# A change to a kernel

A Trainium2 kernel in raw Bass. Each change is traced through the code before it is run; then its result is given, and at the end why.

## The inputs

From the reference program:

~~~python
D_MODEL = 2048
BATCH = 1
SEQ = 256
DEPTH = 2
CHUNK = 64
N_MIXERS = 2
N_A = (DEPTH + N_MIXERS - 1) // N_MIXERS
N_B = DEPTH // N_MIXERS
NORM_EPS = 1e-6
SGU_BLOCK = 128
SGU_WIDTH = 2 * D_MODEL
SGU_GROUPS = 16
SGU_GROUP_DIM = SGU_WIDTH // SGU_GROUPS
MLA_HEADS = 16
Q_LORA_RANK = 448
KV_LORA_RANK = 512
QK_NOPE_DIM = 128
QK_ROPE_DIM = 64
V_HEAD_DIM = 128
MLA_WIDTH = MLA_HEADS * V_HEAD_DIM
ROPE_THETA = 10000.0
Q_BLOCK = 128
N_MIXERS_2 = 3
HEAD_DIM = 64
ROPE_DIM = HEAD_DIM // 4
ROPE_THETA_2 = 500000.0
NORM_EPS_2 = 1e-5
A_HEADS = D_MODEL // HEAD_DIM
A_KV_HEADS = A_HEADS // 8
A_GROUP = A_HEADS // A_KV_HEADS
A_WIDTH = A_HEADS * HEAD_DIM
A_KV_WIDTH = A_KV_HEADS * HEAD_DIM
A_IN = 2 * A_WIDTH + 2 * A_KV_WIDTH
A_WINDOW = 128
A_QBLOCK = 128
B_HEADS = D_MODEL // HEAD_DIM
B_KV_GROUPS = 4
B_GROUP = B_HEADS // B_KV_GROUPS
B_WIDTH = B_HEADS * HEAD_DIM
B_KV_WIDTH = B_KV_GROUPS * HEAD_DIM
B_N_BRANCH = 3
CMP_BLOCK = 32
CMP_STRIDE = 16
SLC_BLOCK = 64
def setup_inputs(seed=0):
    out = dict(first_inputs(seed))
    for name, value in second_inputs(seed + 1).items():
        if name != "x":
            out[name + "_2"] = value
    return out
def setup_inputs(seed=0):
    import zlib
    import numpy as np
    out = dict(_drawn_inputs(seed))
    spreads = {}
    factors = {'ada_b': 2.928,
     'sgu_norm_g': 5.804,
     'sgu_b_s': 4.799,
     'mla_q_norm_g': 8.0,
     'mla_kv_norm_g': 3.65,
     'norm_w_2': 8.0,
     'final_norm_w_2': 7.806,
     'a_sinks_2': 4.903,
     'b_cmp_k_pos_2': 8.0,
     'b_cmp_v_pos_2': 16.032}
    for name, (base, spread) in spreads.items():
        noise = np.random.default_rng([zlib.crc32(name.encode()), seed]).standard_normal(out[name].shape)
        drawn = base * np.exp(spread * noise) if base else spread * noise
        out[name] = __import__('jax').numpy.asarray(drawn.astype(out[name].dtype))
    for name, factor in factors.items():
        out[name] = (out[name] * factor).astype(out[name].dtype)
    return out
~~~

## The kernel

This version passes the check below. Parts that the changes do not touch are left out, as marked.

~~~python
from contextlib import ExitStack
import numpy as np
import concourse.bass as bass
from concourse import mybir
from concourse.alu_op_type import AluOpType as ALU
F32 = mybir.dt.float32
F32R = mybir.dt.float32r
I32 = mybir.dt.int32
ACT = mybir.ActivationFunctionType
AX = mybir.AxisListType.X
ds = bass.ds
P = 128
S = 256
TB = S // P
D = 2048
KT = D // P
NB = 512
# ... lines 18 to 24 stand in the diff
SGU_W = 2 * D
SGU_G = 16
# ... lines 27 to 32 left out
QL_P = QL // 4
HPP = 2
HD = 64
NKV = 4
# ... lines 37 to 40 left out
NCMP = (S - 32) // 16 + 1
CL, CS, CH = 32, 16, 256
ADA_C = 512
ADA_N = D // ADA_C
NEG = -1e30
# ... lines 46 to 60 left out
def shape_constants():
    q, k = np.arange(P)[:, None], np.arange(P)[None, :]
    f = np.float32
    add = lambda ok: np.where(ok, 0.0, NEG).astype(f)
    zero = np.zeros((P, P), f)
    chunk = add(k // 64 <= q // 64)
# ... lines 67 to 73 left out
    last = np.arange(NCMP) * CS + CL - 1
# ... lines 75 to 85 left out
def build(nc, T, stages=STAGES):
    es = ExitStack()
    with es:
        def sb(name, cols, dt=F32):
            return es.enter_context(nc.sbuf_tensor(name, [P, cols], dt))
        def sem(name):
            return es.enter_context(nc.semaphore(name))
        def sb_both(name, cols):
            at = -(-nc.sbuf_base // 32) * 32
            plain = sb(name, cols)
            return plain, nc.alloc_sbuf_tensor_at(name + "_r", [P, cols], F32R, offset=at)
        reg_a, reg_a_r = sb_both("reg_a", 2 * TB * D)
# ... lines 98 to 103 stand in the diff
        vec_sb = sb("vec_sb", VEC_N)
        small = sb("small", 640)
        ps = es.enter_context(nc.psum_tensor("ps", [P, 8, NB], F32))
        x_sb = reg_a[:, 0:TB * D].rearrange("p (t n) -> p t n", t=TB)
        y_sb = reg_a[:, TB * D:].rearrange("p (t n) -> p t n", t=TB)
        v_sb = reg_a[:, :].rearrange("p (t n) -> p t n", t=TB)
        x_sgu = reg_h[:, 0:TB * D].rearrange("p (t n) -> p t n", t=TB)
# ... lines 111 to 121 stand in the diff
        split_ring = reg_w_r[:, :].rearrange("p (r e k n) -> p r e k n", r=RING, e=2, k=SPLIT_KT)
# ... lines 123 to 129 stand in the diff
        def vec(name, lo=0, n=None):
            at, w = VEC_AT[name]
            return vec_sb[:, at + lo:at + lo + (w - lo if n is None else n)]
# ... lines 133 to 207 left out
        hidT = [ap.rearrange("p (k n) -> p k n", k=2)
                for ap in (cols(reg_c, 10240, 120), sb("hidden_v", 120)[:, :])]
        k_dup = [tn(cols(reg_c, 5120 + m * 1024, 1024)) for m in range(2)]
# ... lines 211 to 217 stand in the diff
        red = sm(TB * RD)
# ... lines 219 to 234 left out
        w_full = [sem(f"w_full{s}") for s in range(RING)]
        raw_full = [sem(f"raw_full{s}") for s in range(RING)]
        hi_done = sem("hi_done")
# ... lines 238 to 244 stand in the diff
        ada_full = [sem(f"ada_full{j}") for j in range(4)]
# ... lines 246 to 248 left out
        cols_done = sem("cols_done")
# ... lines 250 to 259 stand in the diff
        ms_done = sem("ms_done")
# ... lines 261 to 263 left out
        xT_free = [sem("xT_free0"), sem("xT_free1")]
# ... lines 265 to 272 left out
        y_done = sem("y_done")
# ... lines 274 to 280 stand in the diff
        cT_act = sem("cT_act")
# ... lines 282 to 304 left out
        class Mixer:
            def __init__(self, name, branches):
# ... lines 307 to 317 left out
                self.scores = sem(f"{name}_scores")
# ... lines 319 to 342 left out
        cmp_pv = sem("cmp_pv")
# ... lines 344 to 364 stand in the diff
            n_chunks = blocks * chunks
# ... lines 366 to 374 left out
        def block_done(name, b):
            return (b + 1) * chunks_per[name] + chunk_base[name]
        def filled(c_base, c):
            return 16 * (c_base // RING + c // RING + 1)
        def filled_at(c_base, c, j):
            if isinstance(c, int):
                return filled(c_base, c + j)
# ... lines 382 to 387 stand in the diff
            sp.dma_start(cst_sb[:, :], T["consts"]).then_inc(consts_in, 16)
            sp.dma_start(vec_sb[:, :], T["vecs"]).then_inc(consts_in, 16)
            sp.dma_start(x_sb, T["x"][0].rearrange("(t p) n -> p t n", p=P)).then_inc(x_in, 16)
            def chunk(c, src, rows=P, slot=None, dst=None):
                sp.wait_ge(w_used, c - RING + 1)
                if dst is None:
                    dst = ring[0:rows, slot, :, 0:src.shape[-1]]
                    src = src.rearrange("(k p) n -> p k n", p=rows)
                sp.dma_start(dst, src).then_inc(w_full[slot], 16)
            def raw_chunk(name, c, src, slot, first=False):
                if not first:
                    sp.wait_ge(lo_done, c + (split_base[name] - RING + 1))
                sp.dma_start(raw_ring[:, slot, :, 0:src.shape[-1]], src.rearrange("(k p) n -> p k n", p=P)
                             ).then_inc(raw_full[slot], 16)
            def stream(name, n0, n1, w, col0, cpb=SCPB, width=NB):
                def body(n):
                    for j in range(cpb):
                        raw_chunk(name, cpb * n + j, w[j * 256:(j + 1) * 256, ds(col0 + n * NB, width)], j % RING)
                if n1 - n0 == 1:
                    body(n0)
# ... lines 408 to 422 stand in the diff
            def ada0_tile(t, us, first=False):
                for u in us:
                    for m in range(2):
                        q = 2 * u + m
                        if not first:
                            sp.wait_ge(ada0_used, 4 * t + q - 3)
# ... lines 429 to 433 left out
            sp.dma_start(pos_i[:, :], T["pos"]).then_inc(pos_in, 16)
            sp.dma_start(sinks, T["a_sinks_2"][0:1, :].to_broadcast([P, NKV * HG])).then_inc(sinks_in, 16)
# ... lines 436 to 438 left out
            def uz_block(n):
                if not (isinstance(n, int) and n == 0):
                    sp.wait_ge(mix_done, n)
                sp.dma_start(w_cur, T["w_s"][:, ds(n * GPB * P, GPB * P)].rearrange("p (g n) -> p g n", g=GPB)
                             ).then_inc(wcur_in, 16)
                for part in range(2):
                    if part:
                        if not (isinstance(n, int) and n == 0):
                            sp.wait_ge(y_done, n)
# ... lines 448 to 456 left out
            if stages >= 2:
                stream("mla_in", 0, 6, T["mla_w_in"][0], 0)
                with sp.Fori(0, 4) as i:
                    for u in range(2):
                        pair = 2 * i + u
                        chunk(chunk_base["mla_heads"] + 2 * pair, T["mla_w_uq"][0][:, ds(pair * HPP * QKD, HPP * QKD)],
                              rows=QL_P, slot=2 * u)
                        chunk(chunk_base["mla_heads"] + 2 * pair + 1,
                              T["mla_w_ukv"][0][:, ds(pair * NB, NB)], slot=2 * u + 1)
                stream("mla_out", 0, 4, T["mla_w_out"][0], 0)
# ... lines 467 to 494 stand in the diff
            for tb in range(TB):
                if stages == 5:
                    sp.wait_ge(out_ready, tb + 1)
                sp.dma_start(T["out"][0][tb * P:(tb + 1) * P, :], (x_sb if stages < 5 else y_sb)[:, tb, :]
                             ).then_inc(out_in, 16)
            sp.wait_ge(out_in, 16 * TB)
        ADA_STAGES = ((0, 2 * D, 1), (1, 0, 0), (1, D, 1), (1, 2 * D, 0))
        @block.gpsimd
        def _(pool):
# ... lines 504 to 514 left out
            def init_acc(half, layer, col):
# ... lines 516 to 519 left out
                pool.dma_start(acc[0:1, :], T["ada_b"][layer:layer + 1, col:col + D]).then_inc(acc_init, 16)
            init_acc(0, 0, 0)
            init_acc(1, 0, D)
            pool.dma_start(gate_g[:, :], T["post_g"][0:1, :].to_broadcast([P, D])).then_inc(postg_in, 16)
# ... lines 524 to 534 left out
            pool.wait_ge(w_used, block_done("sgu_uz", 15))
            pool.dma_start(x_sgu, T["x"][0].rearrange("(t p) n -> p t n", p=P)).then_inc(x_back, 16)
# ... lines 537 to 542 stand in the diff
                               ).then_inc(gain_in, 16)
        N_NORMS = min(stages + 1, 5)
        @block.tensor
# ... lines 546 to 581 stand in the diff
            yT_parts = (parts((yT_hi, yT_hi))[0],
                        lambda k, tb: yT_lo[:, k // 4, k % 4 // 2, k % 2, tb * P:(tb + 1) * P])
            def norm_transpose(idx, kp):
                n = idx * KT // 2 + kp
                if n >= 2:
                    pe.wait_ge(xT_free[kp % 2], n // 2)
                for k in range(2):
                    for tb in range(TB):
                        f = (2 * kp + k) * P
                        mm = pe.matmul(ps[:, 6 + kp % 2, k * S + tb * P:k * S + (tb + 1) * P],
                                       x_sb[:, tb, f:f + P], diag[:, tb, :], start=True, stop=True)
                mm.then_inc(xT_done, 1)
# ... lines 594 to 618 left out
            for bank in range(2):
                pe.wait_ge(xT_free[bank], KT // 4)
# ... lines 621 to 662 left out
            if stages >= 2:
# ... lines 664 to 775 left out
                with pe.Fori(0, 3) as i:
                    for par in range(2):
                        heads(i, par)
# ... lines 779 to 785 stand in the diff
                            pe.wait_ge(proj_free, block_base[name] + 2 * i + max(u - 1, 0))
                            gemm_split(*lhs, 2 * u, name, 2 * SCPB * i + SCPB * u)
                pe.wait_ge(ogc_done, CREDIT["ogc_done"] + 8)
                out_blocks("mla_out", oT_mla)
            def kvz(m):
                name = m.name
                if m.branches == 1:
                    gemm_split(*hT_parts, 0, "a_kvz", 0, norm=2)
                    z_name, z_at = "a_kvz", 1
                else:
                    b0 = block_base["b_kv"]
                    for b in range(4):
                        if b >= 2:
                            pe.wait_ge(proj_free, b0 + b - 1)
                        gemm_split(*hT_parts, 2 * (b % 2), "b_kv", SCPB * b, width=NB if b < 3 else 96,
                                   norm=None if b else 3)
                    z_name, z_at = "b_z", 0
# ... lines 803 to 819 left out
                if m.branches == 2:
                    for c in range(2):
                        if c:
                            pe.wait_ge(c_copied, 1)
                        for g in range(NKV):
                            for tb in range(TB):
                                at = (g % 2) * S + tb * P
                                lo = (c * NKV + g) * P
# ... lines 828 to 830 left out
            def compress_w1(c):
                pe.wait_ge(unfolded, c + 1)
                if c:
                    pe.wait_ge(c_copied, 2)
# ... lines 835 to 841 stand in the diff
                                       start=(k == 0), stop=(k == CL // 2 - 1))
                    if k % 4 == 3:
                        mm.then_inc(w1_used, 1)
            def compress_w2(c):
                pe.wait_ge(gelu_done, c + 1)
# ... lines 847 to 858 left out
            def groups(m):
                name, NU = m.name + "_q", m.units
                b0 = block_base[name]
                is_b = m.branches == 2
                def rows(h):
                    return slice((h % 2) * HD, (h % 2 + 1) * HD)
                def scores(g, u):
# ... lines 866 to 871 left out
                    mm.then_inc(m.scores, 1)
# ... lines 873 to 879 left out
                def pv(g, u):
                    h, br = u % HG, u // HG
                    pe.wait_ge(m.ptc_dve if u % 2 else m.ptc_act, (NU // 2) * g + u // 2 + 2)
                    if h == 0:
                        pe.wait_ge(m.o_read, m.reads * (g + 1) + br + is_b)
                    src = raw[br + is_b]
                    v = lambda tb: src[:, tb, ds(NKV * HD + g * HD, HD)]
                    pt = probT2[u % 2]
                    pe.matmul(ps[:, 6, h * HD:(h + 1) * HD], pt[:, 0:P], v(0), start=True, stop=True)
# ... lines 889 to 909 stand in the diff
                    for bank in range(2):
                        pe.wait_ge((m.ptc_act, m.ptc_dve)[bank], (NU // 2) * g + 1)
                        pe.wait_ge(m.ogc_done, g + 1)
                        for j in range(2):
                            for tb in range(TB):
                                pair = 2 * bank + j
# ... lines 916 to 958 left out
                    for bank in range(2):
                        for j in range(2):
                            for tb in range(TB):
                                pair = 2 * bank + j
                                mm = pe.transpose(ps[:, 4 + bank, j * S + tb * P:j * S + (tb + 1) * P],
# ... lines 964 to 974 stand in the diff
                    compress_w2(1)
# ... lines 976 to 981 left out
                pe.wait_ge(m.ogc_done, NKV + 1)
            for m, idx in ((ma, 2), (mb, 3)):
                if m is not None:
                    norm_start(idx)
                    pe.wait_ge(proj_free, block_base["a_kvz" if idx == 2 else "b_kv"])
                    kvz(m)
# ... lines 988 to 994 stand in the diff
            def norm_stats(idx):
# ... lines 996 to 1014 left out
            def split_chunk(name, c, j):
                g, slot = chunk_base[name], j % RING
                act.wait_ge(raw_full[slot], filled_at(split_base[name], c, j))
                if not (isinstance(c, int) and g + c + j < RING):
                    act.wait_ge(w_used, c + (g + j - RING + 1))
                act.activation(split_ring[:, slot, 0], raw_ring[:, slot], ACT.Copy).then_inc(hi_done, 1)
            def splits(name, c, n=SCPB, more=True, start=LEAD):
                for j in range(start, LEAD + n if more else n):
                    split_chunk(name, c, j)
# ... lines 1024 to 1045 left out
            def v_blocks(i, first=False):
                for u in range(2):
                    splits("sgu_v", 2 * SCPB * i + SCPB * u, start=HT_NEXT if first and not u else LEAD)
                    act.wait_ge(w_used, block_done("sgu_v", 2 * i + u))
# ... lines 1050 to 1171 left out
            def kvz(m):
                if m.branches == 1:
                    splits("a_kvz", 0, start=HT_NEXT)
                    act.wait_ge(w_used, block_done("a_kvz", 0))
                    act.activation(raw[0], ps[:, 0:2, :], ACT.Copy).then_inc(proj_free, 1)
                    z_name, z_at = "a_kvz", 1
                else:
                    for b in range(3):
                        splits("b_kv", SCPB * b, start=LEAD if b else HT_NEXT)
                        act.wait_ge(w_used, block_done("b_kv", b))
# ... lines 1182 to 1188 left out
                    splits("b_kv", 3 * SCPB)
                    act.wait_ge(w_used, block_done("b_kv", 3))
# ... lines 1191 to 1197 stand in the diff
                                   ).then_inc(proj_free, 1)
# ... lines 1199 to 1204 left out
                if m.branches == 2:
                    for c in range(2):
                        act.wait_ge(c_turned, c + 1)
                        for bank in range(2):
                            a = act.activation(kcT[c][:, 2 * bank:2 * bank + 2, :],
                                               ps[:, 6 + bank, :].rearrange("p (g s) -> p g s", g=2), ACT.Copy)
# ... lines 1211 to 1220 stand in the diff
                def q_copy(g):
                    act.wait_ge(w_used, block_done(name, g))
                    act.activation(q_grp, ps[:, 0:2, :], ACT.Copy).then_inc(proj_free, 1)
                def exps(g, u):
                    h, br = u % HG, u // HG
                    act.wait_ge(m.max_done, 2 + NU * g + u + 1)
                    for tb in range(TB):
                        n = tb * HG + h
                        blk = prob4[u % 4][:, tb * P:tb * P + (tb + 1) * P]
# ... lines 1230 to 1236 stand in the diff
                    if is_b:
                        act.wait_ge(cmp_shifted, g + 1)
                        act.activation(p_cmp, p_cmp, ACT.Exp, scale=SCALE2).then_inc(cmp_exp, 1)
# ... lines 1240 to 1245 stand in the diff
                                       ACT.Copy).then_inc(cmp_copied, 1)
                    for u in range(NU):
                        if u % 2 == 0:
                            act.wait_ge(m.pt_done, 4 + NU * g + u + 1)
                            act.wait_ge(m.pv_done, NU * g + u + 1)
                            act.activation(probT2[0], ps[:, 4, 0:SCW], ACT.Copy).then_inc(m.ptc_act, 1)
                        if u == NU - 2 and not last:
# ... lines 1253 to 1258 stand in the diff
                    act.wait_ge(m.ogt_done, 2 * g + 1)
# ... lines 1260 to 1274 stand in the diff
                    hT_copies(idx, ("a_kvz", "b_kv")[idx - 2])
# ... lines 1276 to 1283 stand in the diff
                        splits(name, SCPB * b, more=b < 3 or more_after.get(name, False))
                        if stages > idx + 1:
# ... lines 1286 to 1289 left out
        def _(dve):
# ... lines 1291 to 1302 left out
            def norm_x(idx, eps, final=False):
                dve.wait_ge(ssq_done, idx + 1)
                link(dve.tensor_reduce(rms[:, 0:TB], xsq.rearrange("p (t b) -> p t b", t=TB), AX, ALU.add))
                dve.tensor_scalar(rms[:, 0:TB], rms[:, 0:TB], 1.0 / D, eps, ALU.mult, ALU.add).then_inc(ms_done, 1)
# ... lines 1307 to 1317 left out
            def split_chunk(name, c, j):
                slot = j % RING
                dve.wait_ge(hi_done, c + (split_base[name] + j + 1))
                dve.tensor_tensor(split_ring[:, slot, 1], raw_ring[:, slot], split_ring[:, slot, 0].bitcast(F32),
                                  ALU.subtract).then_inc(lo_done, 1)
            def splits(name, c, n=SCPB, more=True, between=(), start=LEAD):
                between = list(between)
                todo = range(start, LEAD + n if more else n)
                for i, j in enumerate(todo):
                    split_chunk(name, c, j)
                    for _ in range(-(-len(between) // (len(todo) - i))):
                        between.pop(0)()
            def hT_copies(idx, name):
                for kp in range(KT // 2):
                    dve.wait_ge(hT_up, idx * KT // 2 + kp + 1)
                    pair = slice(2 * kp, 2 * kp + 2)
# ... lines 1334 to 1391 left out
            def v_blocks(i, first=False):
                for u in range(2):
                    t = 4 * i + 2 * u
                    splits("sgu_v", 2 * SCPB * i + SCPB * u, start=HT_NEXT if first and not u else LEAD,
                           between=ada_gemv(0, t) + ada_gemv(0, t + 1))
# ... lines 1397 to 1475 left out
            def copy_blocks(name, y):
                n = chunks_per[name]
                for b in range(4):
                    splits(name, n * b, n, more=b < 3 or more_after[name],
                           between=[f for t in range(4) for f in ada_gemv(3, 4 * b + t)] if name == "sgu_out" else ())
# ... lines 1481 to 1508 left out
            if stages >= 2:
# ... lines 1510 to 1567 left out
                def heads(i, par, last=False):
# ... lines 1569 to 1571 left out
                    for h in range(HPP):
# ... lines 1573 to 1575 left out
                        for tb in range(TB):
                            lo, hi = tb * P, tb * P + (tb + 1) * P
# ... lines 1578 to 1625 left out
            def rotation_angles():
                two_pi = 2 * np.pi
                parts, rest = [], two_pi
# ... lines 1629 to 1648 left out
                dve.tensor_scalar(turns, turns, -1.0, float(np.pi / 2), ALU.mult, ALU.add).then_inc(trig_in, 1)
# ... lines 1650 to 1663 left out
            def kvz(m):
                def keys(br):
                    src = raw[br + (m.branches == 2)]
                    dve.wait_ge(proj_free, block_base["a_kvz" if m.branches == 1 else "b_kv"] + br + m.branches)
# ... lines 1668 to 1673 left out
                z_name, z_at = ("a_kvz", 1) if m.branches == 1 else ("b_z", 0)
# ... lines 1675 to 1684 left out
                for b in range(2):
                    splits(z_name, SCPB * (b + z_at))
                for br in range(m.branches):
                    dve.wait_ge(m.k_turned, br + 1)
# ... lines 1689 to 1702 stand in the diff
                for a in range(2):
                    for e in range(2):
                        half, k = slice(e * HD, (e + 1) * HD), slice(a * CS // 2, (a + 1) * CS // 2)
# ... lines 1706 to 1710 left out
            def compressed():
# ... lines 1712 to 1714 left out
                dve.tensor_copy(vcmp[0:NCMP, :], ps[0:NCMP, 5, 0:NKV * HD]).then_inc(cmp_kv, 1)
                dve.wait_ge(cmp_kv, 1)
                link(dve.memset(kcmp_grp, 0.0))
            def groups(m):
                name, NU = m.name + "_q", m.units
                is_b = m.branches == 2
# ... lines 1721 to 1730 left out
                def softmax(g, u, step):
                    h = u % HG
                    dve.wait_ge(m.scores, 1 + NU * g + u + 1)
                    dve.wait_ge(m.pt_done, NU * g + u + 1)
                    take_waits()
                    for tb in range(TB):
                        n = tb * HG + h
                        lo, hi = tb * P, tb * P + (tb + 1) * P
# ... lines 1739 to 1744 left out
                def finish(g, read, step):
# ... lines 1746 to 1766 left out
                    if is_b and read:
                        step(dve.tensor_tensor(o_grp, o_grp, o_tmp, ALU.add))
                    if read == m.reads - 1:
                        dve.tensor_tensor(o_grp, o_grp, z_sb[:, :, ds(g * HW, HW)], ALU.mult).then_inc(m.og_done, 1)
# ... lines 1771 to 1779 stand in the diff
                    if is_b:
                        for e in range(2):
                            half = slice(e * HD, (e + 1) * HD)
# ... lines 1783 to 1791 left out
                    if is_b:
# ... lines 1793 to 1801 left out
                        dve.tensor_tensor(pc, pc, cm.rearrange("p (t h n) -> p t h n", t=TB, n=1)
                                          .to_broadcast([P, TB, HG, NCMP]), ALU.subtract).then_inc(cmp_shifted, 1)
# ... lines 1804 to 1810 left out
                    if is_b:
                        dve.wait_ge(cmp_exp, g + 1)
# ... lines 1813 to 1818 stand in the diff
                            dve.wait_ge(m.pv_done, NU * g + u + 1)
                            dve.tensor_copy(probT2[1], ps[:, 5, 0:SCW]).then_inc(m.ptc_dve, 1)
                        if u + 2 < NU:
# ... lines 1822 to 1827 stand in the diff
                                          .to_broadcast([P, TB, HG]), ALU.add).then_inc(m.sink_in, 1)
# ... lines 1829 to 1839 stand in the diff
                        dve.sem_inc(dve_step, 1)
# ... lines 1841 to 1854 stand in the diff
                name = f"{m.name}_out"
                for b in range(4):
                    splits(name, SCPB * b, more=b < 3 or more_after.get(name, False))
                    dve.wait_ge(w_used, block_done(name, b))
# ... lines 1859 to 1875 left out
def kernel(**inputs):
# ... lines 1877 to 1881 left out
    def columns(v, rows=P):
# ... lines 1883 to 1896 left out
    T = {n: nc.dram_tensor(n, v.shape, mybir.dt.from_np(v.dtype), kind="ExternalInput").ap()
         for n, v in arrays.items()}
    T["out"] = nc.dram_tensor("out", (1, S, D), F32, kind="ExternalOutput").ap()
# ... lines 1900 to 1902 left out
~~~

## The check

Each version is built for the chip and then run in the instruction-level simulator with its race detector on. The run must end, and the outputs must be finite and agree with the reference within bounds. A version can fail by a data race, a semaphore race, a deadlock, NaN or inf, wrong values, a read of memory that it has not written, or a refusal by the build. The simulator fills memory that was never written with NaN and refuses most reads of bytes that still belong to an earlier tile.

## Change 1, to the kernel above

~~~diff
--- before.py
+++ after.py
@@ -18,7 +18,6 @@
 CHUNK_KT = 4
 SPLIT_KT = 2
 RING = 4
-CPB = KT // CHUNK_KT
 SCPB = KT // SPLIT_KT
 LEAD = RING - 1
 HT_NEXT = KT // 2 + 1
@@ -98,6 +97,7 @@
         reg_b, reg_b_r = sb_both("reg_b", 2 * TB * D)
         reg_h, reg_h_r = sb_both("reg_h", 2 * KT * S)
         reg_w, reg_w_r = sb_both("reg_w", RING * CHUNK_KT * NB)
+        gate_g, gate_g_r = sb_both("gate_g", D)
         reg_raw = sb("reg_raw", RING * SPLIT_KT * NB)
         reg_c = sb("reg_c", 10465)
         cst_sb = sb("cst_sb", CONST_N)
@@ -111,11 +111,12 @@
         y_sgu = reg_h[:, TB * D:].rearrange("p (t n) -> p t n", t=TB)
         kts = lambda ap: ap.rearrange("p (k s) -> p k s", s=S)
         hT_hi, hT_lo = kts(reg_h_r[:, 0:KT * S]), kts(reg_h_r[:, KT * S:])
-        hT_lo_f, hT = kts(reg_h[:, KT * S:]), kts(reg_h[:, 0:KT * S])
+        hT_lo_f = kts(reg_h[:, KT * S:])
         yT_hi = kts(reg_b_r[:, :])
         yT_lo = reg_a_r[:, :].rearrange("p (a n j s) -> p n a j s", a=2, j=2, s=S)
         oT_mla = (hT_hi, hT_lo)
-        oT_mix = (kts(reg_b_r[:, 0:KT * S]), hT_lo)
+        oT_hi = kts(reg_b_r[:, 0:KT * S])
+        oT_lo = (kts(gate_g_r[:, :]), hT_lo)
         z_sb = reg_b[:, KT * S:].rearrange("p (t n) -> p t n", t=TB)
         ring = reg_w[:, :].rearrange("p (r k n) -> p r k n", r=RING, k=CHUNK_KT)
         raw_ring = reg_raw[:, :].rearrange("p (r k n) -> p r k n", r=RING, k=SPLIT_KT)
@@ -123,7 +124,6 @@
         ada0_buf = reg_b[:, :].rearrange("p (j n) -> p j n", j=4)
         ada_buf = reg_c[:, 0:4 * ADA_C].rearrange("p (j n) -> p j n", j=4)
         ada_acc = reg_c[:, 2048:6144]
-        gate_g = sb("gate_g", D)
         def cst(name, lo=0, n=None):
             at, w = CONST_AT[name]
             return cst_sb[:, at + lo:at + lo + (w - lo if n is None else n)]
@@ -211,7 +211,7 @@
         kcT = [cols(r_, lo, 1024).rearrange("p (g s) -> p g s", g=NKV) for r_, lo in ((reg_c, 7168), (scr, 768))]
         unfold = [cols(reg_c, 8192 + m * 960, 960).rearrange("p (k g n) -> p k g n", k=CL // 2, g=NKV) for m in range(2)]
         kc_dup = tn(gate_g[:, :])
-        w1_ring = reg_raw[:, :].rearrange("p (r k n) -> p r k n", r=RING, k=4)
+        w1_ring = reg_b[:, 0:4096].rearrange("p (r k n) -> p r k n", r=RING, k=4)
         pos_i = es.enter_context(nc.sbuf_tensor("pos_i", [P, TB], I32))
         pos_f = sm(TB)
         ang = sm(TB * RD)
@@ -238,7 +238,6 @@
         lo_done = sem("lo_done")
         w_used = sem("w_used")
         hT_up = sem("hT_up")
-        hT_whole = sem("hT_whole")
         ada0_full = [sem(f"ada0_full{j}") for j in range(4)]
         ada0_used = sem("ada0_used")
         proj_free = sem("proj_free")
@@ -250,10 +249,8 @@
         aff_ready = sem("aff_ready")
         gate_rows = sem("gate_rows")
         gate_read = sem("gate_read")
-        gate_ready = sem("gate_ready")
         postg_in = sem("postg_in")
         dve_step = sem("dve_step")
-        act_step = sem("act_step")
         x_blk = sem("x_blk")
         out_ready = sem("out_ready")
         ssq_done = sem("ssq_done")
@@ -274,7 +271,6 @@
         yt_done = sem("yt_done")
         yT_up = sem("yT_up")
         yT_done = sem("yT_done")
-        craw_done = sem("craw_done")
         c_ssq = sem("c_ssq")
         c_normed = sem("c_normed")
         cT_turned = sem("cT_turned")
@@ -344,21 +340,19 @@
         c_turned = sem("c_turned")
         c_copied = sem("c_copied")
         unfolded = sem("unfolded")
-        w1_full = [sem(f"w1_full{j}") for j in range(RING)]
+        w1_full = [[sem(f"w1{c}_full{j}") for j in range(RING)] for c in "kv"]
         w1_used = sem("w1_used")
-        hid_done = sem("hid_done")
         gelu_done = sem("gelu_done")
         cmp_w2 = sem("cmp_w2")
         cmp_kv = sem("cmp_kv")
-        gates_done = sem("gates_done")
         ysq_done = sem("ysq_done")
         chunk_base, block_base, chunks_per, split_base, whole_base = {}, {}, {}, {}, {}
         c_at = b_at = s_at = 0
         for name, blocks, chunks, split in (
                 ("sgu_v", 8, SCPB, 1), ("sgu_uz", 16, SCPB, 1), ("sgu_out", 4, 2 * SCPB, 1),
                 ("mla_in", 6, SCPB, 1), ("mla_heads", 16, 1, 0), ("mla_out", 4, SCPB, 1),
-                ("a_kvz", 5, SCPB, 1), ("a_q", 4, CPB, 0), ("a_out", 4, SCPB, 1),
-                ("b_kv", 4, SCPB, 1), ("b_z", 4, SCPB, 1), ("b_q", 4, CPB, 0),
+                ("a_kvz", 5, SCPB, 1), ("a_q", 4, SCPB, 1), ("a_out", 4, SCPB, 1),
+                ("b_kv", 4, SCPB, 1), ("b_z", 4, SCPB, 1), ("b_q", 4, SCPB, 1),
                 ("b_out", 4, SCPB, 1)):
             chunk_base[name], block_base[name], chunks_per[name], split_base[name] = c_at, b_at, chunks, s_at
             whole_base[name] = c_at - s_at
@@ -382,6 +376,15 @@
             return c * 4 + (16 * (c_base // RING + j // RING + 1))
         CREDIT = {"ptc_act": 1, "ptc_dve": 1, "ogc_done": 1, "og_done": 1, "ada_used": ADA_N, "pt_done": 2, "pv_done": 1,
                   "ogt_done": 1}
+        SPLIT_AT = {1: {"start": (0,), "scores": (1,), 0: (2,), 1: (3,), 2: (4,), 4: (5,), "tail": (6, 7)},
+                    2: {"start": (0,), "scores": (1,), 0: (2,), 4: (3,), 8: (4,), 12: (5,), "tail": (6, 7)}}
+        def group_splits(m, g, split_chunk, last, tail_too):
+            def split_at(where):
+                if last or (where == "tail" and not tail_too):
+                    return
+                for i in SPLIT_AT[m.branches].get(where, ()):
+                    split_chunk(f"{m.name}_q", SCPB * (g + 1), 2 + LEAD + i)
+            return split_at
         block = es.enter_context(nc.Block())
         @block.sync
         def _(sp):
@@ -408,15 +411,6 @@
                 else:
                     with sp.Fori(n0, n1) as i:
                         body(i)
-            def stream_whole(name, w, between=None):
-                def body(n):
-                    for j in range(CPB):
-                        chunk(chunk_base[name] + CPB * n + j, w[j * 512:(j + 1) * 512, ds(n * NB, NB)], slot=j)
-                body(0)
-                if between is not None:
-                    between()
-                with sp.Fori(1, 4) as n:
-                    body(n)
             w_in = T["sgu_w_in"][0]
             for j in range(RING):
                 raw_chunk("sgu_v", j, w_in[j * 256:(j + 1) * 256, SGU_W:SGU_W + NB], j, first=True)
@@ -467,28 +461,22 @@
             if stages >= 3:
                 w = T["a_w_in_2"][0]
                 stream("a_kvz", 0, 5, w, D)
-                stream_whole("a_q", w)
+                stream("a_q", 0, 4, w, 0)
                 stream("a_out", 0, 4, T["a_w_out_2"][0], 0)
             if stages >= 4:
                 w = T["b_w_in_2"][0]
                 stream("b_kv", 0, 3, w, D)
                 stream("b_kv", 3, 4, w, D, width=96)
+                sp.wait_ge(w_used, chunk_base["b_kv"])
+                for j in range(RING):
+                    sp.dma_start(w1_ring[:, j], T["b_cmp_k_w1_2"][0][j * 512:(j + 1) * 512, :]
+                                 .rearrange("(k p) n -> p k n", p=P)).then_inc(w1_full[0][j], 16)
                 stream("b_z", 0, 4, w, D + 6 * NKV * HD + 96)
                 w2 = T["b_cmp_k_w2_2"][0].rearrange("(k p) n -> p k n", p=P)
                 for m in range(2):
                     sp.dma_start(w2k[:, :, m * HD:(m + 1) * HD], w2).then_inc(w2_in, 16)
                 sp.dma_start(w2v, T["b_cmp_v_w2_2"][0].rearrange("(k p) n -> p k n", p=P)).then_inc(w2_in, 16)
-                def w1(m, name):
-                    for j in range(RING):
-                        if m:
-                            sp.wait_ge(w1_used, j + 1)
-                        else:
-                            sp.wait_ge(lo_done, split_base["b_out"] - RING + 1 + j)
-                        sp.dma_start(w1_ring[:, j], T[name][0][j * 512:(j + 1) * 512, :]
-                                     .rearrange("(k p) n -> p k n", p=P)).then_inc(w1_full[j], 16)
-                w1(0, "b_cmp_k_w1_2")
-                stream_whole("b_q", w, between=lambda: w1(1, "b_cmp_v_w1_2"))
-                sp.wait_ge(w1_used, 2 * RING)
+                stream("b_q", 0, 4, w, 0)
                 stream("b_out", 0, 4, T["b_w_out_2"][0], 0)
             if stages < 5:
                 sp.wait_ge(*x_final(stages, 3))
@@ -537,6 +525,11 @@
             if stages >= 2:
                 pool.wait_ge(proj_free, block_base["sgu_out"] + 4)
                 pool.dma_start(gate_g[:, :], T["post_g"][1:2, :].to_broadcast([P, D])).then_inc(postg_in, 16)
+            if stages >= 4:
+                for j in range(RING):
+                    pool.wait_ge(w1_used, j + 1)
+                    pool.dma_start(w1_ring[:, j], T["b_cmp_v_w1_2"][0][j * 512:(j + 1) * 512, :]
+                                   .rearrange("(k p) n -> p k n", p=P)).then_inc(w1_full[1][j], 16)
             if stages >= 5:
                 pool.wait_ge(w_used, block_done("b_q", NKV - 1))
                 pool.dma_start(last_gain, T["final_norm_w_2"].rearrange("(a n) -> a n", a=1).to_broadcast([P, D])
@@ -546,36 +539,25 @@
         def _(pe):
             pe.wait_ge(consts_in, 32)
             pe.wait_ge(ones_set, 1)
-            def gemm_k(k, lhs, bank, c_base, c, n_k, width=NB, rows=P):
-                j = k // CHUNK_KT
-                slot = (c_base + c + j) % RING if isinstance(c, int) else j % RING
-                if k % CHUNK_KT == 0:
-                    pe.wait_ge(w_full[slot], filled_at(c_base, c, j))
+            def gemm_k(k, hi, lo, bank, name, c, n_k=KT, width=NB, norm=None):
+                j = k // SPLIT_KT
+                if k % SPLIT_KT == 0:
+                    pe.wait_ge(lo_done, c + (split_base[name] + j + 1))
+                    if norm is not None:
+                        pe.wait_ge(xT_free[j % 2], norm * KT // 4 + j // 2 + 1)
+                w_hi, w_lo = (split_ring[:, j % RING, e, k % SPLIT_KT, 0:width] for e in range(2))
                 for tb in range(TB):
-                    mm = pe.matmul(ps[:, bank + tb, 0:width], lhs[0:rows, k, tb * P:(tb + 1) * P],
-                                   ring[0:rows, slot, k % CHUNK_KT, 0:width], start=(k == 0), stop=(k == n_k - 1))
-                if k % CHUNK_KT == CHUNK_KT - 1:
+                    out = ps[:, bank + tb, 0:width]
+                    pe.matmul(out, hi(k, tb), w_hi, start=(k == 0), stop=False)
+                    pe.matmul(out, hi(k, tb), w_lo, start=False, stop=False)
+                    mm = pe.matmul(out, lo(k, tb), w_hi, start=False, stop=(k == n_k - 1))
+                if k % SPLIT_KT == SPLIT_KT - 1:
                     mm.then_inc(w_used, 1)
-            def gemm(lhs, bank, c_base, c, n_k=KT, width=NB, rows=P):
-                for k in range(n_k):
-                    gemm_k(k, lhs, bank, c_base, c, n_k, width, rows)
+                    if norm is not None and j + 2 < KT // 2:
+                        norm_transpose(norm, j + 2)
             def gemm_split(hi, lo, bank, name, c, n_k=KT, width=NB, norm=None):
                 for k in range(n_k):
-                    j = k // SPLIT_KT
-                    if k % SPLIT_KT == 0:
-                        pe.wait_ge(lo_done, c + (split_base[name] + j + 1))
-                        if norm is not None:
-                            pe.wait_ge(xT_free[j % 2], norm * KT // 4 + j // 2 + 1)
-                    w_hi, w_lo = (split_ring[:, j % RING, e, k % SPLIT_KT, 0:width] for e in range(2))
-                    for tb in range(TB):
-                        out = ps[:, bank + tb, 0:width]
-                        pe.matmul(out, hi(k, tb), w_hi, start=(k == 0), stop=False)
-                        pe.matmul(out, hi(k, tb), w_lo, start=False, stop=False)
-                        mm = pe.matmul(out, lo(k, tb), w_hi, start=False, stop=(k == n_k - 1))
-                    if k % SPLIT_KT == SPLIT_KT - 1:
-                        mm.then_inc(w_used, 1)
-                        if norm is not None and j + 2 < KT // 2:
-                            norm_transpose(norm, j + 2)
+                    gemm_k(k, hi, lo, bank, name, c, n_k, width, norm)
             def parts(pair):
                 return [lambda k, tb, t=t: t[:, k, tb * P:(tb + 1) * P] for t in pair]
             hT_parts = parts((hT_hi, hT_lo))
@@ -779,7 +761,8 @@
                 heads(3, 0)
                 heads(3, 1, last=True)
                 def out_blocks(name, pair):
-                    lhs = parts(pair)
+                    lhs = parts(pair) if len(pair) == 2 else (
+                        parts(pair[:1])[0], lambda k, tb: pair[1 + k // 8][:, k, tb * P:(tb + 1) * P])
                     pe.wait_ge(proj_free, block_base[name])
                     with pe.Fori(0, 2) as i:
                         for u in range(2):
@@ -835,7 +818,7 @@
                 for k in range(CL // 2):
                     j = k // 4
                     if k % 4 == 0:
-                        pe.wait_ge(w1_full[j], 16 * (c + 1))
+                        pe.wait_ge(w1_full[c][j], 16)
                     for hh in range(2):
                         mm = pe.matmul(ps[:, 4 + 2 * c + hh, 0:NKV * NCMP], w1_ring[:, j, k % 4, hh * P:(hh + 1) * P],
                                        unfold[c][:, k, :, :].rearrange("p g n -> p (g n)"),
@@ -889,21 +872,21 @@
                     pe.matmul(ps[:, 7, h * HD:(h + 1) * HD], pt[:, P:2 * P], v(0), start=True, stop=False)
                     pe.matmul(ps[:, 7, h * HD:(h + 1) * HD], pt[:, 2 * P:3 * P], v(1),
                               start=False, stop=True).then_inc(m.pv_done, 1)
-                tail = 4 if is_b else 3
+                tail = 4
                 fill = {"start": 2, "turned": 1, "scores": 1}
-                fill.update({u: 1 for u in range(0, 14, 2)} if is_b else {0: 2, 1: 2, 2: 2, 3: 2, 4: 1})
+                fill.update({u: 1 for u in range(0, 14, 2)} if is_b else {0: 2, 1: 2, 2: 2, 3: 1, 4: 1})
                 if is_b:
                     fill["cmp"] = 1
                 assert tail + sum(fill.values()) == KT
                 def first_queries(g):
                     pe.wait_ge(proj_free, b0 + g)
                     for k in range(tail):
-                        gemm_k(k, hT, 0, whole_base[name], CPB * g, KT)
+                        gemm_k(k, *hT_parts, 0, name, SCPB * g)
                 def group(g, last=False, tail_too=True):
                     k_next = [tail]
                     def next_queries(where):
                         for _ in range(0 if last else fill.get(where, 0)):
-                            gemm_k(k_next[0], hT, 0, whole_base[name], CPB * (g + 1), KT)
+                            gemm_k(k_next[0], *hT_parts, 0, name, SCPB * (g + 1))
                             k_next[0] += 1
                     next_queries("start")
                     pe.wait_ge(m.q_roped, g + 1)
@@ -964,11 +947,9 @@
                                                   o_grp[:, tb, pair * P:(pair + 1) * P], ident)
                         mm.then_inc(m.ogt_done, 1)
                 pe.wait_ge(proj_free, b0)
-                for q in range(4):
-                    pe.wait_ge(hT_whole, 4 * (1 + is_b) - 3 + q)
-                    for k in range(4 * q, 4 * q + 4):
-                        gemm_k(k, hT, 0, whole_base[name], 0, KT)
-                    if is_b and q == 1:
+                for k in range(KT):
+                    gemm_k(k, *hT_parts, 0, name, 0)
+                    if is_b and k == KT // 2 - 1:
                         compress_w1(1)
                         compress_w2(0)
                 if is_b:
@@ -988,7 +969,7 @@
                     if idx == 3:
                         compress_w1(0)
                     groups(m)
-                    out_blocks(f"{m.name}_out", oT_mix)
+                    out_blocks(f"{m.name}_out", (oT_hi, *oT_lo))
         @block.scalar
         def _(act):
             act_n = [0]
@@ -1191,7 +1172,7 @@
                     act.activation(gates, ps[:, 2:4, 0:96], ACT.Sigmoid).then_inc(proj_free, 1)
                     z_name, z_at = "b_z", 0
                 def z_block(b):
-                    splits(z_name, SCPB * (b + z_at), more=b < 3)
+                    splits(z_name, SCPB * (b + z_at))
                     act.wait_ge(w_used, block_done(z_name, b + z_at))
                     bank = 2 * ((b + z_at) % 2)
                     act.activation(z_sb[:, :, b * NB:(b + 1) * NB], ps[:, bank:bank + 2, :], ACT.Silu
@@ -1211,10 +1192,10 @@
                         a.then_inc(c_copied, 1)
                 z_block(2)
                 z_block(3)
-            def compress():
-                for c in range(2):
-                    act.wait_ge(w1_used, (c + 1) * RING)
-                    act.activation(hidT[c], ps[:, 4 + 2 * c:6 + 2 * c, 0:NKV * NCMP], ACT.Gelu_apprx_tanh).then_inc(gelu_done, 1)
+            def gelu(c):
+                act.wait_ge(w1_used, (c + 1) * RING)
+                act.activation(hidT[c], ps[:, 4 + 2 * c:6 + 2 * c, 0:NKV * NCMP], ACT.Gelu_apprx_tanh
+                               ).then_inc(gelu_done, 1)
             def groups(m):
                 name, NU = m.name + "_q", m.units
                 is_b = m.branches == 2
@@ -1230,7 +1211,9 @@
                         a = act.activation(blk, blk, ACT.Exp, bias=nmx2[:, n:n + 1],
                                            accum_out=sums2[br][:, n:n + 1])
                     a.then_inc(m.exp_done, 1)
-                def group(g, last=False):
+                def group(g, last=False, tail_too=True):
+                    split_at = group_splits(m, g, split_chunk, last, tail_too)
+                    split_at("start")
                     act.wait_ge(m.turned, 2 * g + 1)
                     act.activation(qT_grp[:, 0:2, :], ps[:, 4, :].rearrange("p (j s) -> p j s", j=2), ACT.Copy
                                    ).then_inc(m.qT_act, 1)
@@ -1240,6 +1223,7 @@
                     act.wait_ge(m.og_done, g + 1)
                     exps(g, 0)
                     exps(g, 1)
+                    split_at("scores")
                     if is_b:
                         act.wait_ge(cmp_turned, g + 1)
                         act.activation(pT_cmp[0:HG * NCMP], ps[0:HG * NCMP, 7, 0:S].rearrange("p (t n) -> p t n", t=TB),
@@ -1253,6 +1237,8 @@
                             q_copy(g + 1)
                         if u + 2 < NU:
                             exps(g, u + 2)
+                        split_at(u)
+                    split_at("tail")
                     if not is_b:
                         act.wait_ge(m.sink_in, g + 1)
                         act.activation(sink_e, sink_e, ACT.Exp).then_inc(m.sink_exp, 1)
@@ -1260,15 +1246,22 @@
                     for bank in range(2):
                         if bank:
                             act.wait_ge(m.ogt_done, 2 * g + 2)
-                        act.activation(oT_mix[0][:, ds(4 * g + 2 * bank, 2), :],
+                        act.activation(oT_hi[:, ds(4 * g + 2 * bank, 2), :],
                                        ps[:, 4 + bank, :].rearrange("p (j s) -> p j s", j=2), ACT.Copy
                                        ).then_inc(m.ogc_up, 1)
                 act.sem_inc(m.ptc_act, 1)
+                if is_b:
+                    gelu(0)
+                for j in range(LEAD, SCPB + LEAD):
+                    if is_b and j == LEAD + SCPB // 2:
+                        gelu(1)
+                    split_chunk(name, 0, j)
                 q_copy(0)
-                with act.Fori(0, NKV - 1) as g:
+                for j in range(SCPB + LEAD, SCPB + LEAD + 2):
+                    split_chunk(name, 0, j)
+                with act.Fori(0, NKV - 2) as g:
                     group(g)
-                for j in range(LEAD):
-                    split_chunk(f"{m.name}_out", 0, j)
+                group(NKV - 2, tail_too=False)
                 group(NKV - 1, last=True)
             for m, idx in ((ma, 2), (mb, 3)):
                 if m is not None:
@@ -1276,8 +1269,6 @@
                     if idx == 2:
                         rotation_angles()
                     kvz(m)
-                    if idx == 3:
-                        compress()
                     groups(m)
                     name = f"{m.name}_out"
                     for b in range(4):
@@ -1689,14 +1680,9 @@
                     dve.tensor_copy(kT_all[br][:, 2:4, :], ps[:, 5, :].rearrange("p (g s) -> p g s", g=2)
                                     ).then_inc(m.kT_dve, 1)
                 for b in range(2, 4):
-                    splits(z_name, SCPB * (b + z_at), more=b < 3)
+                    splits(z_name, SCPB * (b + z_at))
                     if m.branches == 2:
                         unfold_blocks(b - 2)
-                dve.wait_ge(w_used, block_done(z_name, 3 + z_at))
-                for q in range(4):
-                    k = slice(4 * q, 4 * q + 4)
-                    dve.tensor_tensor(hT[:, k, :], hT_hi[:, k, :].bitcast(F32), hT_lo[:, k, :].bitcast(F32), ALU.add
-                                      ).then_inc(hT_whole, 1)
             def unfold_blocks(c):
                 pos = vec(("pos_k", "pos_v")[c])
                 dve.wait_ge(c_copied, c + 1)
@@ -1771,9 +1757,11 @@
                 def rope_q(g, after):
                     dve.wait_ge(proj_free, b0 + g + 1)
                     rotate(q_grp, HG, after).then_inc(m.q_roped, 1)
-                def group(g, last=False):
+                def group(g, last=False, tail_too=True):
                     k_at[0] = 0
                     step = mark(g)
+                    split_at = group_splits(m, g, split_chunk, last, tail_too)
+                    split_at("start")
                     dve.wait_ge(m.scores, NU * g + 1)
                     for br in range(m.branches):
                         v = dve.tensor_copy(kT_grp[br].rearrange("p (g s) -> p g s", g=1), kT_all[br][:, ds(g, 1), :])
@@ -1813,6 +1801,7 @@
                         step(dve.tensor_reduce(cm, p_cmp.rearrange("p (m n) -> p m n", n=NCMP), AX, ALU.add))
                         step(dve.tensor_scalar(cm, cm, 1e-30, None, ALU.max))
                         finish(g, 0, step)
+                    split_at("scores")
                     for u in range(NU):
                         if u % 2:
                             dve.wait_ge(m.pt_done, 4 + NU * g + u + 1)
@@ -1822,6 +1811,7 @@
                             softmax(g, u + 2, step)
                         if is_b and u == HG:
                             finish(g, 1, step)
+                        split_at(u)
                     if not is_b:
                         dve.wait_ge(m.max_done, 2 + NU * (g + 1))
                         dve.tensor_tensor(t8(sink_e), t8(nmx2), sink_grp.rearrange("p (t h) -> p t h", t=1)
@@ -1829,11 +1819,12 @@
                     if not last:
                         rope_q(g + 1, step)
                     finish(g, m.reads - 1, step)
+                    split_at("tail")
                     for bank in range(2):
                         dve.wait_ge(m.ogc_up, 2 * g + bank + 1)
                         k = ds(4 * g + 2 * bank, 2)
-                        v = dve.tensor_tensor(oT_mix[1][:, k, :], ps[:, 4 + bank, :].rearrange("p (j s) -> p j s", j=2),
-                                              oT_mix[0][:, k, :].bitcast(F32), ALU.subtract)
+                        v = dve.tensor_tensor(oT_lo[isinstance(g, int)][:, k, :], ps[:, 4 + bank, :].rearrange("p (j s) -> p j s", j=2),
+                                              oT_hi[:, k, :].bitcast(F32), ALU.subtract)
                     v.then_inc(m.ogc_done, 1)
                     while k_at[0] < GROUP_STEPS:
                         k_at[0] += 1
@@ -1841,14 +1832,16 @@
                 for what, n in ((m.max_done, 2), (m.pt_done, 4), (m.pv_done, 2), (m.ptc_dve, 1), (m.scores, 1),
                                 (m.ogc_done, 1), (m.o_read, m.reads), (m.og_done, 1)):
                     dve.sem_inc(what, n)
+                splits(name, 0)
                 rope_q(0, None)
                 if is_b:
                     compressed()
+                for j in range(SCPB + LEAD, SCPB + LEAD + 2):
+                    split_chunk(name, 0, j)
                 base[0] = steps[0]
-                with dve.Fori(0, NKV - 1) as g:
+                with dve.Fori(0, NKV - 2) as g:
                     group(g)
-                for j in range(LEAD):
-                    split_chunk(f"{m.name}_out", 0, j)
+                group(NKV - 2, tail_too=False)
                 group(NKV - 1, last=True)
                 steps[0] += GROUP_STEPS * NKV
             def residual(m):
~~~

### Trace

1. Hunks in order.
- `CPB` is removed. `gate_g` moves up and gains an F32R alias `gate_g_r`. `hT` is removed.
- `oT_mix` splits into `oT_hi` (`reg_b_r[:, 0:4096]`) and `oT_lo = (kts(gate_g_r), hT_lo)`.
- `w1_ring` moves from `reg_raw` to `reg_b[:, 0:4096]`.
- Six semaphores go. `w1_full` becomes two sets of four.
- `a_q` and `b_q` become split streams of 8 chunks per block. `group_splits` and `SPLIT_AT` are new.
- SP: `stream_whole` goes, the K-side w1 load moves before `b_z`, and the q streams become `stream`. Pool: the V-side w1 load arrives.
- PE: `gemm_k` becomes the hi/lo form, `tail` is 4, and `w1_full[c][j]` and a three-part `out_blocks` appear.
- ACT and DVE: `z_block` and its splits always run ahead, `gelu(c)` is placed between splits, `split_at` calls are added, the loop shrinks to `NKV - 2`, and the `hT_whole` adds go.

2. Space and names. `gate_g` keeps its 2048 columns and the alias occupies the same bytes, so SBUF does not grow. Semaphores: six removed, four added. The old `gemm` and `gemm_k` have no remaining printed caller. The `heads` bodies are left out, so a leftover call there cannot be checked.

3. Split numbering at the z-to-q seam. `splits(z_name, SCPB * (b + z_at))` with b=3 runs j=3..10, so j=8,9,10 are chunks 0,1,2 of q block 0. SP streams q directly after z, so `split_base` is contiguous. ACT then does `range(LEAD, SCPB + LEAD)`, j=3..10, and DVE does `splits(name, 0)`, also 3..10. Both then do j=11,12, which are block 1 chunks 3,4. All bases are multiples of 8, so `j % RING` is the right slot. No chunk is skipped or repeated.

4. Numbering inside groups. `split_chunk(q, SCPB * (g + 1), 2 + LEAD + i)` with i=0..7 gives j=5..12.
- g=0: chunks 13..20, following on from 12.
- g=1: chunks 21..28.
- g=2, `tail_too=False`: i=0..5, chunks 29,30,31 and then 32,33,34, the first three of `*_out`.
- g=3 does none.

The out loop then starts at LEAD=3. For a register c, `filled_at` gives `c * 4 + 16*(...)`; at c=8 that adds 32, two rounds of the ring, which is correct.

5. Can ACT's slot wait deadlock with PE in mixer a? Splitting chunk n waits for chunk n-4 to be used. Relative to block g+1, split i writes chunk 5+i and needs chunk i+1.
- PE `first_queries` uses k 0..3, chunks 0,1, so "start" (i=0) is met.
- PE "start" uses k 4,5 (chunk 2) and "turned"+"scores" use chunk 3. u=0 uses chunk 4, u=1 chunk 5, u=2 chunk 6, u=3 and u=4 chunk 7.
- ACT i=1 at "scores" needs chunk 2, i=2 at u=0 needs 3, i=3 at u=1 needs 4, i=4 at u=2 needs 5, i=5 at u=4 needs 6.

Each is produced at an earlier PE place. In the other direction, chunks through 4 exist when the group starts. Chunk 5, used at PE u=1, is split at "start"; chunk 6 at "scores"; chunk 7 at u=0. That side closes as well.

6. Tail in mixers a and b. i=6 needs chunk 7 and i=7 needs chunk 8, which is `first_queries(g+2)`. Could PE reach that only after something ACT does after its tail, such as `sink_exp` or the `ogc_up` copies? In the PE group the last statement is the `ogt_done` transpose pair, directly followed by `pe.wait_ge(proj_free, b0)` of the outer function. So `first_queries` stands before the transposes. It waits `proj_free` for q_copy(g+1), which ACT does at `u == NU - 2`, before its tail. Chunks 8,9 were split at i=3,4. The exact `og_done` wait line is left out; if it preceded `first_queries`, mixer a would lock through `sink_exp`. The printed order gives no sign of that.

7. Mixer b places. fill is start 2, turned 1, scores 1, cmp 1, u=0,2,..,12 one each: 12 plus tail 4 = 16. Chunk 4 ends at u=0, chunk 5 at u=4, chunk 6 at u=8, chunk 7 at u=12. ACT i=3 at u=4 needs 4, i=4 at u=8 needs 5, i=5 at u=12 needs 6. All met. `q_copy(g+1)` at u=14 follows PE's u=12.

8. Start of b's groups. ACT `gelu(0)` waits `w1_used` 4, given by PE `compress_w1(0)` before `groups`. ACT then splits j=3..6; j=6 needs chunk 2. `gelu(1)` waits `w1_used` 8, from `compress_w1(1)` after k=7, which is chunk 3, already split. `compress_w1(1)` also needs `unfolded` 2, which DVE gives in kvz before `splits(name, 0)`. `compress_w2(0)` needs `gelu_done` 1. Chunk 7 is split after `gelu(1)` and PE resumes by itself. No cycle. DVE `rope_q(0)` comes after all its j=3..10, and ACT's `q_copy(0)` is before j=11,12. Chunk 12 needs `first_queries(1)`, released by `q_copy(0)`. This closes.

9. `w1_ring` against `oT_hi` in `reg_b[0:4096]`. The SP load waits `sp.wait_ge(w_used, chunk_base["b_kv"])`, so all `a_out` matmuls, the last readers of a's `oT_hi`, are complete. PE reads under `w1_full[0][j] >= 16`. Pool overwrites quarter j after `w1_used >= j + 1`; the increment is on the last matmul of that quarter, and the Trainium skill says TensorE matmuls complete in program order. The V side has its own semaphores, so two queues never fill one count. ACT's first `oT_hi` write comes after `gelu(1)` waited for `w1_used` 8. `z_sb` starts at 4096, so it is disjoint. Hidden aliases cannot be listed, but `raw[0]` is read by a's `pv` while `oT_hi` is live, so it does not lie there.

10. `gate_g` as `oT_lo[0]`. The loop g is a register with values 0,1, so `oT_lo[isinstance(g, int)]` picks `gate_g_r`, k at most 4+2+1=7 of 8. Groups 2,3 are Python ints and pick `hT_lo`, k 8..15. `pair[1 + k // 8]` reads exactly those. In b, `kc_dup` also occupies `gate_g`; its transposes end before `c_copied` 2, for which DVE waits in `unfold_blocks(1)` before any group write. The next `kc_dup` write after a's use comes after b_kv results, which PE issues after `a_out`. Ordered.

11. Early overwrite of `hT_lo`? Group 2 writes k 8..11 while block 3's queries read all k. Those queries are spent in fills before group 2's transposes. DVE writes only after `ogc_up`, which follows `ogt_done`. PE order closes it. `last_gain` still waits for `block_done("b_q", 3)`, now 4*8 chunks.

12. Removed waits. DVE's `w_used` wait at the end of kvz guarded the in-place sum only. SP's `w1_used` wait guarded `reg_raw`, which no longer holds w1. The raw ring keeps its `lo_done` wait.

13. Weighing. No fault follows from the printed lines. The riskiest new access is ACT's `oT_hi` write over `w1_ring`, closed by `act.wait_ge(w1_used, (c + 1) * RING)`. The riskiest wait is the tail split, closed by the transposes standing last in PE's group. What is left is hidden names and one hidden wait position. The forecast is a pass.

Verdict before the run: it passes the check (chance of passing: 81 in 100).

### Result

The version passed the check.

## Why change 1 passed

A near version failed with a data race:

~~~text
RaceCondition: Single-core race (core 0)
WRITE(reg_h_r_51) without proper synchronization with prior op READ(reg_h_r_51) which is PE instruction #5693, but this WRITE is only synchronized with PE instructions through #5686.
Prior Instruction I-5232 :  PE Matmult out=[dt.float32@ps_set:[[4096, 128], [1, 512]]] in=[dt.float32r@reg_w_r_52_set+4096:[[8192, 128], [1, 512]], dt.float32r@reg_h_r_51_set+5120:[[8192, 128], [1, 128]]] start_tensor_calc=False stop_tensor_calc=False tile_size=(128, 128) tile_position=(0, 0) 
[cut]
~~~

From that version to this one (the hunks that bear on the fault; 3 others are left out):

~~~diff
--- before.py
+++ after.py
@@ -98,4 +98,5 @@
         reg_h, reg_h_r = sb_both("reg_h", 2 * KT * S)
         reg_w, reg_w_r = sb_both("reg_w", RING * CHUNK_KT * NB)
+        gate_g, gate_g_r = sb_both("gate_g", D)
         reg_raw = sb("reg_raw", RING * SPLIT_KT * NB)
         reg_c = sb("reg_c", 10465)
@@ -115,5 +116,6 @@
         yT_lo = reg_a_r[:, :].rearrange("p (a n j s) -> p n a j s", a=2, j=2, s=S)
         oT_mla = (hT_hi, hT_lo)
-        oT_mix = (kts(reg_b_r[:, 0:KT * S]), hT_lo)
+        oT_hi = kts(reg_b_r[:, 0:KT * S])
+        oT_lo = (kts(gate_g_r[:, :]), hT_lo)
         z_sb = reg_b[:, KT * S:].rearrange("p (t n) -> p t n", t=TB)
         ring = reg_w[:, :].rearrange("p (r k n) -> p r k n", r=RING, k=CHUNK_KT)
@@ -761,5 +762,6 @@
                 heads(3, 1, last=True)
                 def out_blocks(name, pair):
-                    lhs = parts(pair)
+                    lhs = parts(pair) if len(pair) == 2 else (
+                        parts(pair[:1])[0], lambda k, tb: pair[1 + k // 8][:, k, tb * P:(tb + 1) * P])
                     pe.wait_ge(proj_free, block_base[name])
                     with pe.Fori(0, 2) as i:
@@ -1822,6 +1824,6 @@
                         dve.wait_ge(m.ogc_up, 2 * g + bank + 1)
                         k = ds(4 * g + 2 * bank, 2)
-                        v = dve.tensor_tensor(oT_mix[1][:, k, :], ps[:, 4 + bank, :].rearrange("p (j s) -> p j s", j=2),
-                                              oT_mix[0][:, k, :].bitcast(F32), ALU.subtract)
+                        v = dve.tensor_tensor(oT_lo[isinstance(g, int)][:, k, :], ps[:, 4 + bank, :].rearrange("p (j s) -> p j s", j=2),
+                                              oT_hi[:, k, :].bitcast(F32), ALU.subtract)
                     v.then_inc(m.ogc_done, 1)
                     while k_at[0] < GROUP_STEPS:
~~~

The place that could most easily break is where the low half of the attention output is stored. Change 1 makes the queries split matmuls: `gemm_k(k_next[0], *hT_parts, 0, name, SCPB * (g + 1))` and the other `gemm_k` calls of `groups` read `hT_lo` for every k of every block. The near version still used `oT_mix`, whose low half is `hT_lo`, so DVE wrote groups' results over inputs that later blocks needed.

The message fits this. Offset 5120 is 4096 + 4*256, so k=4 of `hT_lo`. Weight offset 4096 is slot 2, which is chunk 2. The write is likely group 1's `k = ds(4 * g + 2 * bank, 2)` at bank 0, ordered only through the first four transposes. Four more transposes and three matmuls then reach #5693 from #5686, which matches PE going on to block 3's k=4.

The protecting line is `oT_lo[isinstance(g, int)][:, k, :]`. Register groups 0 and 1 go to `gate_g_r` (k 0..7). Only groups 2 and 3 write `hT_lo`, at k 8..15. Block 3's queries are the last, and the last of them stand in group 2's fills, before its transposes. The rule, from the code and message: a write must be ordered after every read of the old bytes. In the near version, block 3's k 0..3 also read group 0's output.

On a chip. No chip run of this version is shown, and a pass in the simulator leaves that open.

The trace in hindsight. The forecast was right. Step 11 decided it, together with step 10's index check: block 3's queries end before group 2's transposes, and groups 0 and 1 never touch `hT_lo`. Step 13 ranked the `oT_hi` write over `w1_ring` as riskiest; the near run's fault, a group 1 write to `hT_lo`, lay in the place that steps 10 and 11 closed.

Step 6 rested on left-out lines for the place of `first_queries` and of the `og_done` wait. The seven-instruction gap in the message agrees with its order of `first_queries`, and the pass settles the doubt about a lock. Step 9's placement of `raw[0]` and step 2's doubt about a leftover call also rested on left-out lines; the pass closes both. Step 10 did not test `gate_g`'s earlier gate contents, whose readers are left out.

To carry over. When a change makes a loop read a second operand half that was idle before, list every buffer that borrows that half and find the last read of it across later iterations, including work prefetched for the next block.
